# A change to a kernel

A Trainium2 kernel in Tile. Each change is traced through the code before it is run; then its result is given, and at the end why.

## The inputs

From the reference program:

~~~python
D_MODEL = 1024
BATCH = 1
SEQ = 1024
DEPTH = 1
A_HEADS = 4
A_HEAD_DIM = 64
A_WIDTH = A_HEADS * A_HEAD_DIM
IDX_HEADS = 4
IDX_DIM = 64
TOPK_MAX = 256
B_GROUPS = 4
B_WIDTH = 256
B_GROUP_DIM = B_WIDTH // B_GROUPS
CHUNK = 128
C_HEADS = 4
C_HEAD_DIM = 32
C_V_DIM = 2 * C_HEAD_DIM
C_WIDTH = C_HEADS * C_V_DIM
N_BRANCH = 3
D_FF = 4 * D_MODEL
Q_BLOCK = 128
EPS = 1e-6
NEG = -1e30
IN_SIZES = (
    A_WIDTH, A_WIDTH, A_WIDTH,
    IDX_HEADS * IDX_DIM, IDX_DIM, IDX_HEADS,
    2 * B_WIDTH,
    C_HEADS * 2 * C_HEAD_DIM,
    C_HEADS * 2 * C_HEAD_DIM,
    C_WIDTH,
    N_BRANCH * D_MODEL,
)
N_IN = sum(IN_SIZES)
kernel_name = "hybrid_dsa_gmlp_diffattn_gated"
_first_inputs = setup_inputs
_narrow_inputs = setup_inputs
~~~

The reference program's inputs, by name, type and shape:

~~~text
x: float32 [1, 1024, 1024]
attn_norm_g: float32 [1, 1024]
w_in: float32 [1, 1024, 5444]
idx_k_norm_g: float32 [1, 64]
idx_k_norm_b: float32 [1, 64]
sgu_norm_g: float32 [1, 256]
sgu_norm_b: float32 [1, 256]
sgu_w_s: float32 [1, 4, 128, 128]
sgu_b_s: float32 [1, 4, 128]
diff_lambda: float32 [1, 4, 32]
diff_subln_g: float32 [1, 64]
w_branch_a: float32 [1, 256, 1024]
w_branch_b: float32 [1, 256, 1024]
w_branch_c: float32 [1, 256, 1024]
w_out: float32 [1, 1024, 1024]
mlp_norm_g: float32 [1, 1024]
w_ff1: float32 [1, 1024, 4096]
w_ff2: float32 [1, 4096, 1024]
final_norm_g: float32 [1024]
~~~

## The kernel

This version passes the check below. Parts that the changes do not touch are left out, as marked.

~~~python
import math
from contextlib import ExitStack, nullcontext
import concourse.bass as bass
import concourse.tile as tile
from concourse import mybir
from concourse.masks import make_identity
F32 = mybir.dt.float32
F32R = mybir.dt.float32r
BF16 = mybir.dt.bfloat16
F16 = mybir.dt.float16
I32 = mybir.dt.int32
AF = mybir.ActivationFunctionType
ALU = mybir.AluOpType
P = 128
S = 1024
D = 1024
NT = S // P
KC = D // P
D_FF = 4096
TOPK = 256
EPS = 1e-6
NEG = -1e30
LAM_INIT = 0.8 - 0.6 * math.exp(0.0)
INT_MIN = -(2 ** 31)
INT_MAX = 2 ** 31 - 1
GELU_C = math.sqrt(2.0 / math.pi)
O_AQ, O_AK, O_AV, O_IQ, O_IK, O_B, O_CQ, O_CK, O_CV, O_G = (
    0, 256, 512, 768, 1024, 1092, 1604, 1860, 2116, 2372)
IKW = 68
def trunk_kernel(tc, x, attn_g, w_in, ikg, ikb, sgug, sgub, sguw, sgubs, dlam, dsub,
# ... lines 31 to 34 left out
    w_out, w_ff1, w_ff2, out = w_out[0], w_ff1[0], w_ff2[0], out[0]
    with ExitStack() as top:
        cst = top.enter_context(tc.tile_pool(name="cst", bufs=1, reuse_waits="tile"))
        bigctx = top.enter_context(ExitStack())
        wp = bigctx.enter_context(tc.tile_pool(name="wp", bufs=1, reuse_waits="tile", side="right"))
        big = bigctx.enter_context(tc.tile_pool(name="big", bufs=4, reuse_waits="tile", side="right"))
        dram = top.enter_context(tc.tile_pool(name="dram", bufs=1, space=bass.MemoryType.DRAM))
        def dma(dst, src):
            nc.sync.dma_start(dst, src)
        spool = [None]
        def small(shape, name, bufs=4, dtype=F32):
            return spool[0].tile(shape, dtype, name=name, tag=name, bufs=bufs)
        def hi(t):
            return t.bitcast(F32)
        def load_slab(pool, src, k0, c0, kc, nb, bufs):
            br, bh, bl = bufs
            shape = [P, kc, nb]
            sz = "%d" % (kc * nb)
            raw = pool.tile(shape, F32, name="wr", tag="wr" + sz, bufs=br)
            dma(raw, src[k0:k0 + kc * P, c0:c0 + nb].rearrange("(k p) n -> p k n", p=P))
            if bh:
                H = pool.tile(shape, F32R, name="wh", tag="wh" + sz, bufs=bh)
                L = pool.tile(shape, F32R, name="wl", tag="wl" + sz, bufs=bl)
            else:
                HL = pool.tile([P, 2, kc, nb], F32R, name="whl", tag="whl" + sz, bufs=bl)
                H, L = HL[:, 0], HL[:, 1]
            nc.scalar.copy(H, raw)
            nc.gpsimd.tensor_tensor(L, raw, hi(H), op=ALU.subtract)
            return H, L
        def mm(ps, pairs, gate=None):
            n = len(pairs)
            for i, (st, mv) in enumerate(pairs):
                with tc.issue_after(gate()) if gate else nullcontext():
                    nc.tensor.matmul(ps, st, mv, start=(i == 0), stop=(i == n - 1))
        def split_pairs(chunks):
            pairs = []
            for sh, sl, mh, ml in chunks:
                pairs += [(sh, mh), (sh, ml), (sl, mh)]
            return pairs
        W1 = (2, 3, 3)
        ident = cst.tile([P, P], F32, name="ident")
        make_identity(nc, ident)
        nhalf = cst.tile([P, 8], F32, name="nhalf")
        nc.vector.memset(nhalf, -0.5)
        def rstd_of(ms, shape, name):
            r = small(shape, name)
            nc.gpsimd.tensor_tensor(r, ms, nhalf[:, 0:shape[1]], op=ALU.pow)
            return r
        def rms_apply(xt, gbc, dst, junk):
            ssq = small([P, 1], "ssq")
            nc.scalar.activation(junk, xt, AF.Square, accum_out=ssq)
            ms = small([P, 1], "ms")
            nc.vector.tensor_scalar(ms, ssq, 1.0 / D, EPS, op0=ALU.mult, op1=ALU.add)
            r = rstd_of(ms, [P, 1], "rstd")
            return nc.vector.scalar_tensor_tensor(dst, xt, r, gbc, op0=ALU.mult, op1=ALU.mult)
        def to_T(hn, i, TH, TL, tpool):
            half, c = divmod(i, 4)
            for cg in range(2):
                tp = tpool.tile([P, 4, P], F32, name="tp", tag="tp")
                for k in range(4):
                    nc.tensor.transpose(tp[:, k, :], hn[:, (4 * cg + k) * P:(4 * cg + k + 1) * P], ident)
                dH = TH[half][:, 4 * cg:4 * cg + 4, c * P:(c + 1) * P]
                dL = TL[half][:, 4 * cg:4 * cg + 4, c * P:(c + 1) * P]
                nc.scalar.copy(dH, tp)
                nc.vector.tensor_tensor(dL, tp, hi(dH), op=ALU.subtract)
        def big_pair(name):
            Hs = [big.tile([P, 8, 512], F32R, name=name + "H", tag="big") for _ in range(2)]
            Ls = [big.tile([P, 8, 512], F32R, name=name + "L", tag="big") for _ in range(2)]
            return Hs, Ls
        t_g = {z: [dram.tile([P, S], F32, name="t_%s%d" % (z, j)) for j in range(8)] for z in "abc"}
        y_s = {z: [[dram.tile([P, S], F32, name="y_%s%d%d" % (z, l, c)) for c in range(2)] for l in range(2)]
               for z in "abc"}
        hH, hL = big_pair("h")
        with ExitStack() as ph:
            p1 = ph.enter_context(tc.tile_pool(name="p1", bufs=1, reuse_waits="tile"))
            spool[0] = p1
            pss = ph.enter_context(tc.tile_pool(name="pss", bufs=3, space=bass.MemoryType.PSUM))
            pst = ph.enter_context(tc.tile_pool(name="pst", bufs=2, space=bass.MemoryType.PSUM))
            pso = ph.enter_context(tc.tile_pool(name="pso", bufs=1, space=bass.MemoryType.PSUM))
            psm = ph.enter_context(tc.tile_pool(name="psm", bufs=2, space=bass.MemoryType.PSUM))
            def stk(name, dtype=F32R):
                return p1.tile([P, S], dtype, name=name, tag="stk", bufs=6)
            NE = 4
            def ebuf(name, dtype=F32):
                return p1.tile([P, S], dtype, name=name, tag="E", bufs=NE)
            def eu(name, dtype=F32):
                return p1.tile([P, 1088], dtype, name=name, tag="Eu", bufs=2)
            def ring(tag, bufs, n, dt=F32):
                def f(name, shape=(P, n), dtype=dt):
                    return p1.tile(list(shape), dtype, name=name, tag=tag, bufs=bufs)
                return f
# ... lines 126 to 132 left out
            YW = 2176
            def ybuf(name, dtype=F32R):
                return p1.tile([P, YW], dtype, name=name, tag="y", bufs=2)
            def mmps():
                return psm.tile([P, 512], F32, name="mm", tag="mm")
            def spsum():
                return pss.tile([P, 512], F32, name="S", tag="S")
            def load_cols(c0):
                return [load_slab(wp, w_in, 512 * i, c0, 4, 256, W1) for i in range(2)]
            def load_st(c0):
                return load_slab(wp, w_in, 0, c0, 8, P, W1)
            warm = pt("warm", dtype=BF16)
            nc.vector.memset(warm, 1.0)
            wps = pso.tile([P, 512], F32, name="O", tag="O")
            for _ in range(12):
                nc.tensor.matmul(wps, warm[:, 0:P], warm, start=True, stop=True)
            AHEAD = 2
            xts, normed = [], []
            g_bc = stk("g_bc", F32)
            for i in range(NT):
# ... lines 153 to 155 left out
                if i == 0:
# ... lines 157 to 162 left out
                    for s in range(2):
                        raw = wp.tile([P, 4, 256], F32, name="wr", tag="wr1024", bufs=W1[0])
# ... lines 165 to 181 left out
                to_T(xt, i, hH, hL, pst)
            def cols(slabs):
                return {k: (slabs[k // 4][0][:, k % 4, :], slabs[k // 4][1][:, k % 4, :]) for k in range(KC)}
            def tok_chunks(i, ws):
                half, c = divmod(i, 4)
                cs = slice(c * P, (c + 1) * P)
                return [(hH[half][:, k, cs], hL[half][:, k, cs]) + ws[k] for k in range(KC)]
            def tr_chunks(half, w, lo=0):
                H, L = w
                return [(H[:, k, :], L[:, k, :], hH[half][:, k, lo:512], hL[half][:, k, lo:512])
                        for k in range(KC)]
            vscr = {"c": dram.tile([4, P, 8, P], F32, name="cvs"), "a": dram.tile([4, P, 8, P], F32, name="avs")}
            def store_v(ps, key, i):
                vt = st2("vt", (P, 4, 2, 64), F32R)
                pv = ps[:, 0:256].rearrange("p (h e) -> p h e", h=4)
                nc.scalar.copy(vt[:, :, 0, :], pv)
                nc.vector.tensor_tensor(vt[:, :, 1, :], pv, hi(vt[:, :, 0, :]), op=ALU.subtract)
                dma(vscr[key].rearrange("h p k e -> p h k e")[:, :, i, :],
                    hi(vt).rearrange("p h l e -> p h (l e)"))
            ikn = sja("ikn", (P, NT, 64), F32)
            wh_sc = p1.tile([P, NT, 4], F32, name="wh_sc")
            mv = p1.tile([P, NT, 2], F32, name="ikmv")
# ... lines 204 to 213 left out
            cm = p1.tile([P, 2 * S], BF16, name="cm")
# ... lines 215 to 221 left out
            sg_bc = p1.tile([P, 256], F32, name="sg_bc")
            sb_bc = p1.tile([P, 256], F32, name="sb_bc")
            dma(sg_bc, sgug[0].partition_broadcast(P))
            dma(sb_bc, sgub[0].partition_broadcast(P))
            subg = p1.tile([P, 1], F32, name="subg")
# ... lines 227 to 231 left out
            neglam = p1.tile([P, 1], F32, name="neglam")
# ... lines 233 to 236 left out
            wT = p1.tile([P, 4, P], F32, name="wsT")
            tp = pst.tile([P, 4, P], F32, name="tp", tag="tp")
# ... lines 239 to 243 left out
            bsT = p1.tile([P, 4], F32, name="bsT")
            tp = pst.tile([P, 4, P], F32, name="tp", tag="tp")
# ... lines 246 to 257 left out
            for g in range(2):
                tp = pst.tile([P, 4, P], F32, name="tp", tag="tp")
# ... lines 260 to 266 left out
            def new_scr(name):
                return [[dram.tile([P, S], F32, name="%s%d%d" % (name, j, l)) for l in range(2)] for j in range(2)]
            def proj_T(c0, scr, lo0=0, gate=None):
                for jt in range(2):
                    w_ = load_st(c0 + jt * P)
                    for half in range(2):
# ... lines 273 to 276 left out
                        H = st2("stH", (P, 512), F32R)
                        L = st2("stL", (P, 512), F32R)
# ... lines 279 to 290 left out
            QT = list(range(2, NT))
# ... lines 292 to 295 left out
            def cmask(i, n):
                return cm[:, S - P * i:S - P * i + n]
            index_mm = []
            def index_head(h):
                j, r = divmod(h, 2)
                Q = stk("iQ")
# ... lines 302 to 326 left out
            M = {}
            NQ = len(QT)
            ON_ACT = (7, 6)
            thr = p1.tile([P, NQ], F32, name="selthr")
            def to_float(K, tag):
                t = small([P, NQ], "selt", 2, I32)
                f = small([P, NQ], tag, 2, I32)
                nc.vector.tensor_scalar(t, K, 31, INT_MAX, op0=ALU.arith_shift_right, op1=ALU.bitwise_and)
                nc.vector.tensor_tensor(f, K, t, op=ALU.bitwise_xor)
                return f
            def sjunk(i):
                return (sja if i in ON_ACT else sjd)("junk")
            def selection():
                for a, i in enumerate(QT):
                    nc.vector.memset(thr[:, a:a + 1], float(P * (i + 1) - TOPK * (2 if i in ON_ACT else 1)))
                K = small([P, NQ], "selK", 1, I32)
# ... lines 343 to 411 left out
            def pv_pair(Pt, j, V, finish):
                O = pso.tile([P, 256], F32, name="O", tag="O")
                last = 2 * j + 1
                for m_ in range(j + 1):
                    blocks = [(kt, q) for kt in (2 * m_, 2 * m_ + 1) for q in range(2) if kt <= 2 * j + q]
                    w = len(blocks) * P
                    tp = pst.tile([P, 4, P], F32, name="tp", tag="tp")
                    order = sorted(range(len(blocks)), key=lambda b: -blocks[b][1])
                    def tr(b):
                        kt, q = blocks[b]
                        return nc.tensor.transpose(tp[:, b, :], Pt[q][:, kt * P:(kt + 1) * P], ident)
# ... lines 423 to 427 left out
                    H = pt("ptH")
                    L = pt("ptL")
# ... lines 430 to 440 left out
            def softmax_tile(logits, n, mask, scale, name):
                E = ebuf(name)
# ... lines 443 to 456 left out
            def c_attention():
                o_s = [dram.tile([P, 4, 256], F32, name="o_s%d" % g) for g in range(2)]
                scale = 32.0 ** -0.5
                for h in range(4):
# ... lines 461 to 470 left out
                    V = stk("cV")
                    dma(hi(V), vscr["c"][h].rearrange("p k e -> p (k e)"))
                    for j in range(4):
# ... lines 474 to 479 left out
                                def logits(a, b, sub=sub, i=i):
                                    ps = spsum()[:, 0:b - a]
                                    nc.tensor.matmul(ps, Qs[sub][:, i * P:(i + 1) * P], Ks[sub][:, a:b],
                                                     start=True, stop=True)
                                    return ps
# ... lines 485 to 498 left out
                        def finish(O, lo, j=j, h=h, r1s=r1s):
                            oT = oa("oT", (64, 256))
                            nc.vector.tensor_tensor(oT, O[0:64, :], lo, op=ALU.add)
                            tp = pst.tile([P, 4, P], F32, name="tp", tag="tp")
                            for q in range(2):
                                nc.tensor.transpose(tp[:, q, 0:64], oT[:, q * P:(q + 1) * P], ident[0:64, 0:64])
                            ot = oa("ot", (P, 2, 64))
                            for q in range(2):
                                nc.scalar.activation(ot[:, q, :], tp[:, q, 0:64], AF.Copy, scale=r1s[q])
                            dma(o_s[j // 2][:, 2 * (j % 2):2 * (j % 2) + 2, h * 64:(h + 1) * 64], ot)
                        pv_pair(Pt, j, V, finish)
                        yield
                for g in range(2):
                    tps = [pst.tile([P, 4, P], F32, name="tp", tag="tp") for _ in range(2)]
# ... lines 513 to 537 left out
            def sgu():
                def gelu2(ps, dst):
                    sq = g1("gsq")
                    nc.scalar.activation(sq, ps, AF.Square)
                    nc.vector.tensor_scalar(sq, sq, 0.044715, 1.0, op0=ALU.mult, op1=ALU.add)
                    nc.vector.tensor_tensor(sq, sq, ps, op=ALU.mult)
                    nc.scalar.activation(sq, sq, AF.Tanh, scale=GELU_C)
                    nc.vector.scalar_tensor_tensor(dst, sq, 1.0, ps, op0=ALU.add, op1=ALU.mult)
                vs = cols(load_cols(O_B + 256))
                vn_s = [dram.tile([P, 4, 256], F32, name="vn_s%d" % g) for g in range(2)]
# ... lines 548 to 592 left out
            def proj_v(c0, key):
                slabs = cols(load_cols(c0))
                for i in range(NT):
                    ps = mmps()
                    mm(ps[:, 0:256], split_pairs(tok_chunks(i, slabs)))
                    store_v(ps, key, i)
                    yield
            def gate_tile(z, w_, half):
                ps = mmps()
                mm(ps, split_pairs(tr_chunks(half, w_)))
                t = st2("gt")
                nc.scalar.activation(t, ps, AF.Tanh, scale=0.5)
                return t
            def gate_weights(z, j):
                return load_st(O_G + "abc".index(z) * D + j * P)
            EARLY = 4
            def gates(z, n):
                for j in range(n):
                    w_ = gate_weights(z, j)
                    for half in range(2):
                        dma(t_g[z][j][:, half * 512:half * 512 + 512], gate_tile(z, w_, half))
                        yield
            def branch_weights(z, j):
                raw, bH, bL = g1("wr", (P, 2, P)), g1("wh", (P, 2, P), F32R), g1("wl", (P, 2, P), F32R)
                dma(raw, w_br[z][:, j * P:(j + 1) * P].rearrange("(k p) n -> p k n", p=P))
                nc.scalar.copy(bH, raw)
                nc.gpsimd.tensor_tensor(bL, raw, hi(bH), op=ALU.subtract)
                return bH, bL
            def branch_product(t, w_, y, hs):
                (bH, bL), (yH, yL) = w_, y
                ps = mmps()
                mm(ps, split_pairs([(bH[:, k, :], bL[:, k, :], yH[k][:, hs], yL[k][:, hs]) for k in range(2)]))
                nc.vector.scalar_tensor_tensor(t, t, 1.0, ps, op0=ALU.add, op1=ALU.mult)
            def load_y(z, tiles):
                for l in range(2):
                    for c in range(2):
                        dma(hi(tiles[l][c]), y_s[z][l][c])
                return tiles
# ... lines 631 to 657 left out
            def a_attention():
                scale = 64.0 ** -0.5
                for h in range(4):
# ... lines 661 to 668 left out
                    V = stk("aV")
# ... lines 670 to 675 left out
                            def logits(a, b, i=i):
                                ps = spsum()[:, 0:b - a]
                                nc.tensor.matmul(ps, Q[:, i * P:(i + 1) * P], K1[:, a:b], start=True, stop=False)
                                nc.tensor.matmul(ps, Q[0:64, i * P:(i + 1) * P], K2[0:64, a:b],
                                                 start=False, stop=True)
                                return ps
# ... lines 682 to 686 left out
                        def finish(O, lo, j=j, rs=rs, jq=jq):
                            yf = oa("yf", (64, 256))
                            yt = [oa("yt", (64, 256), F32R) for _ in range(2)]
                            nc.vector.tensor_tensor(yf, O[0:64, :], lo, op=ALU.add)
                            nc.scalar.copy(yt[0], yf)
                            nc.vector.tensor_tensor(yt[1], yf, hi(yt[0]), op=ALU.subtract)
                            for l in range(2):
                                dma(y_s["a"][l][jq][rs, j * 256:(j + 1) * 256], hi(yt[l]))
                        pv_pair(Pt, j, V, finish)
                        yield
            def chain(*gens):
                for g in gens:
                    yield from g
            done = set()
            def mark(name):
                done.add(name)
                return
                yield
            def zipped(*gens):
                gens = list(gens)
                while gens:
                    for g in list(gens):
                        if next(g, 0) == 0:
                            gens.remove(g)
                        else:
                            yield
            def step(g, n=1):
                for _ in range(n):
                    if next(g, 0) == 0:
                        return False
                return True
            def run_all(g):
                while next(g, 0) is None:
                    pass
            sel = selection()
            PER, count = 2, [0]
            def gate():
                count[0] += 1
                return index_mm[min(count[0] // PER, len(index_mm) - 1)]
# ... lines 726 to 752 left out
            for raw in raws:
                H, L = [ebuf(nm, F32R).rearrange("p (k n) -> p k n", k=2) for nm in ("waH", "waL")]
# ... lines 755 to 760 left out
            for j in range(8):
                for half in range(2):
# ... lines 763 to 772 left out
                    nc.scalar.activation(dH, t, AF.Copy, scale=0.5)
                    nc.vector.scalar_tensor_tensor(mL[half][:, j, :], t, 0.5, hi(dH), op0=ALU.mult, op1=ALU.subtract)
        with ExitStack() as ph:
            p2 = ph.enter_context(tc.tile_pool(name="p2", bufs=1, reuse_waits="tile"))
            spool[0] = p2
            psm = ph.enter_context(tc.tile_pool(name="psm2", bufs=6, space=bass.MemoryType.PSUM))
            pst = ph.enter_context(tc.tile_pool(name="pst2", bufs=2, space=bass.MemoryType.PSUM))
            def mmps():
                return psm.tile([P, 512], F32, name="mm2", tag="mm2")
            x3 = [p2.tile([P, D], F32, name="x3_%d" % i) for i in range(NT)]
            h2 = [p2.tile([P, 8, 512], F32R, name="h2H%d" % i) for i in range(2)]
            h2L = [p2.tile([P, 8, 512], F32R, name="h2L%d" % i) for i in range(2)]
            gm = p2.tile([P, D], F32, name="gm")
            for i in range(NT):
                dma(x3[i], x[i * P:(i + 1) * P, :])
            dma(gm, mlp_g[0].partition_broadcast(P))
            def wo_pairs(i, slab, k0):
                half, c = divmod(i, 4)
                cs = slice(c * P, (c + 1) * P)
                return split_pairs([(mH[half][:, k0 + k, cs], mL[half][:, k0 + k, cs],
                                     slab[0][:, k, :], slab[1][:, k, :]) for k in range(4)])
            for s in range(4):
                slabs = [load_slab(wp, w_out, 512 * i, s * 256, 4, 256, W1) for i in range(2)]
                banks = [mmps() if i < 6 else pst.tile([P, 512], F32, name="tp2", tag="tp")
                         for i in range(NT)] if s < 3 else None
                if s < 3:
                    for kh in range(2):
                        for i in range(NT):
                            ps = banks[i][:, 0:256]
                            prs = wo_pairs(i, slabs[kh], 4 * kh)
                            for n_, (st_, mv_) in enumerate(prs):
                                nc.tensor.matmul(ps, st_, mv_, start=(kh == 0 and n_ == 0),
                                                 stop=(kh == 1 and n_ == len(prs) - 1))
                for i in range(NT):
                    if s < 3:
                        ps = banks[i][:, 0:256]
                    else:
                        ps = mmps()[:, 0:256]
                        mm(ps, wo_pairs(i, slabs[0], 0) + wo_pairs(i, slabs[1], 4))
                    xs = x3[i][:, s * 256:(s + 1) * 256]
                    nc.vector.tensor_tensor(xs, xs, ps, op=ALU.add)
                    if s == 3:
                        hn = p2.tile([P, D], F32, name="hn", tag="hn", bufs=2)
                        rms_apply(x3[i], gm, hn, hn)
                        to_T(hn, i, h2, h2L, pst)
            first = [load_slab(wp, w_ff1, 512 * i, 0, 4, 256, W1) for i in range(2)]
            def ff1_pairs(slabs, jt, half):
                js = slice(jt * P, (jt + 1) * P)
                return split_pairs([(slabs[k // 4][0][:, k % 4, js], slabs[k // 4][1][:, k % 4, js],
                                     h2[half][:, k, :], h2L[half][:, k, :]) for k in range(KC)])
            ahead = {}
            for half in range(2):
                for jt in range(2):
                    ahead[half, jt] = mmps()
                    mm(ahead[half, jt], ff1_pairs(first, jt, half))
            bigctx.close()
            fp = ph.enter_context(tc.tile_pool(name="fp", bufs=1, reuse_waits="tile", side="right"))
            FG = 4
            NG = D_FF // (FG * P)
            WF = (3, 0, 5)
            for g in range(NG):
                aH = [fp.tile([P, FG, 512], F32R, name="aH", tag="aH", bufs=2) for _ in range(2)]
                aL = [fp.tile([P, FG, 512], F32R, name="aL", tag="aL", bufs=2) for _ in range(2)]
                for s in range(FG // 2):
                    started = g == 0 and s == 0
                    if not started:
                        slabs = [load_slab(fp, w_ff1, 512 * i, g * FG * P + s * 256, 4, 256, WF) for i in range(2)]
                    for half in range(2):
                        for jt in range(2):
                            f = 2 * s + jt
                            if started:
                                ps = ahead[half, jt]
                            else:
                                ps = mmps()
                                mm(ps, ff1_pairs(slabs, jt, half))
                            r = fp.tile([P, 512], F32, name="r", tag="r", bufs=2)
                            nc.scalar.activation(r, ps, AF.Relu)
                            nc.vector.tensor_tensor(r, r, r, op=ALU.mult)
                            dH = aH[half][:, f, :]
                            nc.scalar.copy(dH, r)
                            nc.vector.tensor_tensor(aL[half][:, f, :], r, hi(dH), op=ALU.subtract)
                last = g == NG - 1
                half_ms = []
                if last:
                    dma(gm, fin_g.partition_broadcast(P))
                for s in range(2):
                    slabs = [load_slab(fp, w_ff2, (g * FG + 2 * i) * P, s * 512, 2, 512, WF) for i in range(2)]
                    for i in range(NT):
                        half, c = divmod(i, 4)
                        cs = slice(c * P, (c + 1) * P)
                        ps = mmps()
                        mm(ps, split_pairs([(aH[half][:, k, cs], aL[half][:, k, cs],
                                             slabs[k // 2][0][:, k % 2, :], slabs[k // 2][1][:, k % 2, :])
                                            for k in range(FG)]))
                        xs = x3[i][:, s * 512:(s + 1) * 512]
                        nc.vector.tensor_tensor(xs, xs, ps, op=ALU.add)
                        if not last:
                            continue
                        gs = gm[:, s * 512:(s + 1) * 512]
                        t = p2.tile([P, D], F32, name="fin", tag="hn", bufs=2)
                        ssq = small([P, 1], "ssq%d" % s, NT)
                        nc.scalar.activation(t[:, 0:512], xs, AF.Square, accum_out=ssq)
                        if s == 0:
                            ms0 = small([P, 1], "ms0", NT)
                            nc.vector.tensor_scalar(ms0, ssq, 1.0 / D, EPS, op0=ALU.mult, op1=ALU.add)
                            half_ms.append(ms0)
                            nc.gpsimd.tensor_tensor(xs, xs, gs, op=ALU.mult)
                            continue
                        ms = small([P, 1], "ms")
                        nc.vector.scalar_tensor_tensor(ms, ssq, 1.0 / D, half_ms[i], op0=ALU.mult, op1=ALU.add)
                        xg = t[:, 512:D]
                        nc.vector.tensor_tensor(xg, xs, gs, op=ALU.mult)
                        r = rstd_of(ms, [P, 1], "rstd")
                        nc.scalar.activation(x3[i][:, 0:512], x3[i][:, 0:512], AF.Copy, scale=r)
                        nc.vector.tensor_scalar(xs, xg, r, None, op0=ALU.mult)
                        dma(out[i * P:(i + 1) * P, :], x3[i])
_INS = ["x", "attn_norm_g", "w_in", "idx_k_norm_g", "idx_k_norm_b", "sgu_norm_g", "sgu_norm_b", "sgu_w_s",
        "sgu_b_s", "diff_lambda", "diff_subln_g", "w_branch_a", "w_branch_b", "w_branch_c", "w_out",
        "mlp_norm_g", "w_ff1", "w_ff2", "final_norm_g"]
_OUTS = [((1, S, D), "float32")]
def kernel(**inputs):
# ... lines 894 to 900 left out
    for name in _INS:
        a = _np.ascontiguousarray(inputs[name])
        arrays[f"in_{name}_dram"] = a
        args.append(nc.dram_tensor(f"in_{name}_dram", a.shape, _mybir.dt.from_np(a.dtype), kind="ExternalInput").ap())
    for i, (shape, dtype) in enumerate(_OUTS):
        dt = _mybir.dt.from_np(_np.dtype(dtype))
        args.append(nc.dram_tensor(f"out_{i}_dram", shape, dt, kind="ExternalOutput").ap())
# ... lines 908 to 912 left out
~~~

## The check

Each version is built for the chip and then run in the instruction-level simulator with its race detector on. The run must end, and the outputs must be finite and agree with the reference within bounds. A version can fail by a data race, a semaphore race, a deadlock, NaN or inf, wrong values, a read of memory that it has not written, or a refusal by the build. The simulator fills memory that was never written with NaN and refuses most reads of bytes that still belong to an earlier tile. Tile gives a tile its slot at its first write; tiles of one tag take their slots in the order in which the code first writes them, while other ready work may be reordered; a deadlock over slots is found when the kernel is built.

## Change 1, to the kernel above

~~~diff
--- before.py
+++ after.py
@@ -772,120 +772,267 @@
                     dH = mH[half][:, j, :]
                     nc.scalar.activation(dH, t, AF.Copy, scale=0.5)
                     nc.vector.scalar_tensor_tensor(mL[half][:, j, :], t, 0.5, hi(dH), op0=ALU.mult, op1=ALU.subtract)
+        FF_PAIRS = D_FF // (2 * P)
+        a_s = {n: dram.tile([P, FF_PAIRS, 512], F32, name="a_s%d" % n) for n in range(1, 8)}
+        x3_s = [dram.tile([P, D], F32, name="x3_s%d" % i) for i in range(NT)]
         with ExitStack() as ph:
-            p2 = ph.enter_context(tc.tile_pool(name="p2", bufs=1, reuse_waits="tile"))
-            spool[0] = p2
-            psm = ph.enter_context(tc.tile_pool(name="psm2", bufs=6, space=bass.MemoryType.PSUM))
-            pst = ph.enter_context(tc.tile_pool(name="pst2", bufs=2, space=bass.MemoryType.PSUM))
-            def mmps():
-                return psm.tile([P, 512], F32, name="mm2", tag="mm2")
-            x3 = [p2.tile([P, D], F32, name="x3_%d" % i) for i in range(NT)]
-            h2 = [p2.tile([P, 8, 512], F32R, name="h2H%d" % i) for i in range(2)]
-            h2L = [p2.tile([P, 8, 512], F32R, name="h2L%d" % i) for i in range(2)]
-            gm = p2.tile([P, D], F32, name="gm")
+            pT = ph.enter_context(tc.tile_pool(name="pT", bufs=1, reuse_waits="tile"))
+            AT = [[pT.tile([P, 4, 512], F32, name="AT%d%d" % (h_, g_), tag="t8", bufs=4) for g_ in range(2)]
+                  for h_ in range(2)]
+            with ExitStack() as pw:
+                p2 = pw.enter_context(tc.tile_pool(name="p2", bufs=1, reuse_waits="tile"))
+                spool[0] = p2
+                psm = pw.enter_context(tc.tile_pool(name="psm2", bufs=6, space=bass.MemoryType.PSUM))
+                pst = pw.enter_context(tc.tile_pool(name="pst2", bufs=2, space=bass.MemoryType.PSUM))
+                def mmps():
+                    return psm.tile([P, 512], F32, name="mm2", tag="mm2")
+                x3 = [p2.tile([P, D], F32, name="x3_%d" % i) for i in range(NT)]
+                gm = p2.tile([P, D], F32, name="gm")
+                for i in range(NT):
+                    dma(x3[i], x[i * P:(i + 1) * P, :])
+                dma(gm, mlp_g[0].partition_broadcast(P))
+                def wo_pairs(i, slab, k0):
+                    half, c = divmod(i, 4)
+                    cs = slice(c * P, (c + 1) * P)
+                    return split_pairs([(mH[half][:, k0 + k, cs], mL[half][:, k0 + k, cs],
+                                         slab[0][:, k, :], slab[1][:, k, :]) for k in range(4)])
+                for s in range(4):
+                    slabs = [load_slab(wp, w_out, 512 * i, s * 256, 4, 256, W1) for i in range(2)]
+                    banks = [mmps() if i < 6 else pst.tile([P, 512], F32, name="tp2", tag="tp")
+                             for i in range(NT)] if s < 3 else None
+                    if s < 3:
+                        for kh in range(2):
+                            for i in range(NT):
+                                ps = banks[i][:, 0:256]
+                                prs = wo_pairs(i, slabs[kh], 4 * kh)
+                                for n_, (st_, mv_) in enumerate(prs):
+                                    nc.tensor.matmul(ps, st_, mv_, start=(kh == 0 and n_ == 0),
+                                                     stop=(kh == 1 and n_ == len(prs) - 1))
+                    for i in (range(NT) if s < 3 else (0, 4, 1, 5, 2, 6, 3, 7)):
+                        if s < 3:
+                            ps = banks[i][:, 0:256]
+                        else:
+                            ps = mmps()[:, 0:256]
+                            mm(ps, wo_pairs(i, slabs[0], 0) + wo_pairs(i, slabs[1], 4))
+                        xs = x3[i][:, s * 256:(s + 1) * 256]
+                        nc.vector.tensor_tensor(xs, xs, ps, op=ALU.add)
+                        if s == 3:
+                            dma(x3_s[i], x3[i])
+                            hn = p2.tile([P, D], F32, name="hn", tag="hn", bufs=2)
+                            rms_apply(x3[i], gm, hn, hn)
+                            half, c = divmod(i, 4)
+                            for cg in range(2):
+                                tp = pst.tile([P, 4, P], F32, name="tp", tag="tp")
+                                for k in range(4):
+                                    nc.tensor.transpose(tp[:, k, :], hn[:, (4 * cg + k) * P:(4 * cg + k + 1) * P],
+                                                        ident)
+                                dst = AT[half][cg][:, :, c * P:(c + 1) * P]
+                                if cg == 0:
+                                    nc.scalar.copy(dst, tp)
+                                else:
+                                    nc.vector.tensor_copy(dst, tp)
+            bigctx.close()
+            with ExitStack() as pa:
+                pA = pa.enter_context(tc.tile_pool(name="pA", bufs=1, reuse_waits="tile"))
+                pC = pa.enter_context(tc.tile_pool(name="pC", bufs=1, reuse_waits="tile", side="right"))
+                psA = pa.enter_context(tc.tile_pool(name="psA", bufs=8, space=bass.MemoryType.PSUM))
+                def bank():
+                    return psA.tile([P, 512], F32, name="ff", tag="ff")
+                def split(dst, src, eng, parts):
+                    n = src.shape[1]
+                    for a in range(0, n, n // parts):
+                        s_ = slice(a, a + n // parts)
+                        nc.scalar.copy(dst[:, 0, s_], src[:, s_])
+                        eng.tensor_tensor(dst[:, 1, s_], src[:, s_], hi(dst[:, 0, s_]), op=ALU.subtract)
+                (A11, A12), (A21, A22) = AT
+                tmpS = pA.tile([P, 4, 512], F32, name="tmpS", tag="WS", bufs=3)
+                HS = {n: pC.tile([P, 2, 4, 512], F32R, name="HS%d" % n) for n in range(1, 8)}
+                def half_op(eng, dst, x_, y_, op):
+                    for a in (0, 2):
+                        eng.tensor_tensor(dst[:, a:a + 2], x_[:, a:a + 2], y_[:, a:a + 2], op=op)
+                def token_side():
+                    split(HS[1], A11, nc.vector, 4)
+                    half_op(nc.vector, tmpS, A21, A22, ALU.add)
+                    split(HS[5], tmpS, nc.vector, 2)
+                    half_op(nc.vector, A21, A11, A21, ALU.subtract)
+                    half_op(nc.vector, A11, tmpS, A11, ALU.subtract)
+                    split(HS[6], A11, nc.vector, 2)
+                    split(HS[2], A12, nc.gpsimd, 2)
+                    split(HS[7], A21, nc.vector, 2)
+                    split(HS[4], A22, nc.gpsimd, 2)
+                    half_op(nc.vector, A12, A12, A11, ALU.subtract)
+                    split(HS[3], A12, nc.vector, 2)
+                ORDER = (1, 5, 6, 2, 7, 4, 3)
+                def load_w1(dp):
+                    B = {}
+                    for kh in range(2):
+                        raw = pA.tile([P, 4, 512], F32, name="wraw", tag="wraw", bufs=2)
+                        dma(raw, w_ff1[512 * kh:512 * kh + 512, dp * 512:dp * 512 + 512]
+                            .rearrange("(k p) n -> p k n", p=P))
+                        rv = raw.rearrange("p k (j e n) -> p k j e n", j=2, e=2)
+                        for e in range(2):
+                            B[kh, e] = rv[:, :, :, e, :]
+                    return B
+                def weight_side(B):
+                    def out(src):
+                        W = pA.tile([P, 2, 4, 2, P], F32R, name="WS", tag="WS", bufs=3)
+                        nc.scalar.copy(W[:, 0], src)
+                        nc.gpsimd.tensor_tensor(W[:, 1], src, hi(W[:, 0]), op=ALU.subtract)
+                        return W
+                    T1 = pA.tile([P, 4, 2, P], F32, name="T1", tag="T1")
+                    T2 = pA.tile([P, 4, 2, P], F32, name="T2", tag="T2")
+                    yield out(B[0, 0])
+                    nc.vector.tensor_tensor(T1, B[0, 1], B[0, 0], op=ALU.subtract)
+                    yield out(T1)
+                    nc.vector.tensor_tensor(T2, B[1, 1], T1, op=ALU.subtract)
+                    yield out(T2)
+                    yield out(B[1, 0])
+                    nc.vector.tensor_tensor(B[0, 1], B[1, 1], B[0, 1], op=ALU.subtract)
+                    yield out(B[0, 1])
+                    nc.vector.tensor_tensor(B[1, 0], B[1, 0], T2, op=ALU.subtract)
+                    yield out(B[1, 0])
+                    yield out(B[1, 1])
+                def ev(name):
+                    return pA.tile([P, 512], F32, name=name, tag="ev", bufs=6)
+                def stream():
+                    for dp in range(FF_PAIRS // 2):
+                        B = load_w1(dp)
+                        for n, W in zip(ORDER, weight_side(B)):
+                            yield dp, n, W
+                ws = stream()
+                queue = [next(ws)]
+                token_side()
+                queue += [next(ws)]
+                st = [None, None]
+                for step_ in range(7 * FF_PAIRS // 2):
+                    nxt = next(ws, None)
+                    if nxt is not None:
+                        queue.append(nxt)
+                    dp, n, W = queue.pop(0)
+                    for j in range(2):
+                        if n == 1:
+                            st[j] = dict(a4=pT.tile([P, 4, 512], F32, name="a4", tag="t8", bufs=4),
+                                         b0=bank(), b2=None)
+                        q = st[j]
+                        if n == 5:
+                            q["b2"] = bank()
+                        ps = bank() if n == 2 else q["b2"] if n in (5, 3) else q["b0"]
+                        prs = split_pairs([(W[:, 0, k, j, :], W[:, 1, k, j, :],
+                                            HS[n][:, 0, k, :], HS[n][:, 1, k, :]) for k in range(4)])
+                        for m_, (s_, mv_) in enumerate(prs):
+                            nc.tensor.matmul(ps, s_, mv_, start=(n in (1, 5, 2) and m_ == 0), stop=(m_ == len(prs) - 1),
+                                             skip_group_check=True)
+                        def square(c, idx):
+                            nc.scalar.activation(c, c, AF.Relu)
+                            nc.scalar.activation(q["a4"][:, idx, :], c, AF.Square)
+                        if n in (1, 6, 7):
+                            t = ev("u")
+                            nc.scalar.copy(t, ps)
+                            q[n] = t
+                        if n == 2:
+                            nc.vector.tensor_tensor(q[1], q[1], ps, op=ALU.add)
+                            square(q[1], 0)
+                        elif n == 7:
+                            nc.vector.tensor_tensor(q[7], q[7], q["b2"], op=ALU.add)
+                            square(q[7], 3)
+                        elif n == 4:
+                            t = ev("c21")
+                            nc.scalar.activation(t, ps, AF.Relu)
+                            nc.scalar.activation(q["a4"][:, 2, :], t, AF.Square)
+                        elif n == 3:
+                            nc.vector.tensor_tensor(q[6], q[6], ps, op=ALU.add)
+                            square(q[6], 1)
+                            a4 = q["a4"]
+                            a11, a12, a21, a22 = [a4[:, x_, :] for x_ in range(4)]
+                            s4 = pT.tile([P, 4, 512], F32, name="s4", tag="t8", bufs=4)
+                            pair = 2 * dp + j
+                            nc.vector.tensor_tensor(s4[:, 0, :], a21, a22, op=ALU.add)
+                            nc.vector.tensor_tensor(s4[:, 1, :], s4[:, 0, :], a11, op=ALU.subtract)
+                            nc.vector.tensor_tensor(s4[:, 2, :], a11, a21, op=ALU.subtract)
+                            nc.vector.tensor_tensor(s4[:, 3, :], a12, s4[:, 1, :], op=ALU.subtract)
+                            for n_, src in ((1, a11), (2, a12), (4, a22), (5, s4[:, 0, :]), (6, s4[:, 1, :]),
+                                            (7, s4[:, 2, :]), (3, s4[:, 3, :])):
+                                dma(a_s[n_][:, pair, :], src)
+        with ExitStack() as ph:
+            pB = ph.enter_context(tc.tile_pool(name="pB", bufs=1, reuse_waits="tile"))
+            spool[0] = pB
+            psB = ph.enter_context(tc.tile_pool(name="psB", bufs=8, space=bass.MemoryType.PSUM))
+            x3 = [pB.tile([P, D], F32, name="x3b_%d" % i) for i in range(NT)]
+            gm = pB.tile([P, D], F32, name="gmb")
+            GROUPS = (3, 3, 3, 3, 3, 1)
+            GM = max(GROUPS)
+            ORDER = (1, 2, 6, 5, 7, 3, 4)
+            def wide(name, tag, bufs, G):
+                return pB.tile([P, GM, 512], F32, name=name, tag=tag, bufs=bufs)[:, 0:G]
+            def stream():
+                p0 = 0
+                for g, G in enumerate(GROUPS):
+                    B = {}
+                    for e in range(2):
+                        R = pB.tile([P, GM, 1024], F32, name="w2raw", tag="w2raw%d" % e)[:, 0:G]
+                        src = w_ff2[p0 * 2 * P:(p0 + G) * 2 * P, :].rearrange("(g e p) n -> e p g n", e=2, p=P)
+                        dma(R, src[e])
+                        for d_ in range(2):
+                            B[e, d_] = R[:, :, d_ * 512:(d_ + 1) * 512]
+                    T1, T2 = wide("T1b", "T1b", 1, G), wide("T2b", "T2b", 1, G)
+                    for n in ORDER:
+                        raw = wide("araw", "araw", 3, G)
+                        dma(raw, a_s[n][:, p0:p0 + G, :])
+                        if n == 6:
+                            nc.vector.tensor_tensor(T1, B[0, 1], B[0, 0], op=ALU.subtract)
+                            nc.vector.tensor_tensor(T2, B[1, 1], T1, op=ALU.subtract)
+                        elif n == 7:
+                            nc.vector.tensor_tensor(B[0, 1], B[1, 1], B[0, 1], op=ALU.subtract)
+                        elif n == 4:
+                            nc.vector.tensor_tensor(B[1, 0], B[1, 0], T2, op=ALU.subtract)
+                        src = {1: B[0, 0], 2: B[1, 0], 6: T2, 5: T1, 7: B[0, 1], 3: B[1, 1], 4: B[1, 0]}[n]
+                        both = []
+                        for nm, s_, eng in (("aS", raw, nc.vector), ("w2S", src, nc.gpsimd)):
+                            t = pB.tile([P, 2, GM, 512], F32R, name=nm, tag=nm, bufs=3)[:, :, 0:G]
+                            for i in range(G):
+                                nc.scalar.copy(t[:, 0, i], s_[:, i])
+                                eng.tensor_tensor(t[:, 1, i], s_[:, i], hi(t[:, 0, i]), op=ALU.subtract)
+                            both.append(t)
+                        yield g, G, n, both
+                    p0 += G
+            def final(i):
+                t = pB.tile([P, D], F32, name="fin", tag="fin", bufs=2)
+                rms_apply(x3[i], gm, x3[i], t)
+                dma(out[i * P:(i + 1) * P, :], x3[i])
+            ws = stream()
+            queue = [next(ws), next(ws)]
             for i in range(NT):
-                dma(x3[i], x[i * P:(i + 1) * P, :])
-            dma(gm, mlp_g[0].partition_broadcast(P))
-            def wo_pairs(i, slab, k0):
-                half, c = divmod(i, 4)
-                cs = slice(c * P, (c + 1) * P)
-                return split_pairs([(mH[half][:, k0 + k, cs], mL[half][:, k0 + k, cs],
-                                     slab[0][:, k, :], slab[1][:, k, :]) for k in range(4)])
-            for s in range(4):
-                slabs = [load_slab(wp, w_out, 512 * i, s * 256, 4, 256, W1) for i in range(2)]
-                banks = [mmps() if i < 6 else pst.tile([P, 512], F32, name="tp2", tag="tp")
-                         for i in range(NT)] if s < 3 else None
-                if s < 3:
-                    for kh in range(2):
-                        for i in range(NT):
-                            ps = banks[i][:, 0:256]
-                            prs = wo_pairs(i, slabs[kh], 4 * kh)
-                            for n_, (st_, mv_) in enumerate(prs):
-                                nc.tensor.matmul(ps, st_, mv_, start=(kh == 0 and n_ == 0),
-                                                 stop=(kh == 1 and n_ == len(prs) - 1))
-                for i in range(NT):
-                    if s < 3:
-                        ps = banks[i][:, 0:256]
+                dma(x3[i], x3_s[i])
+            dma(gm, fin_g.partition_broadcast(P))
+            b0, b2 = [None] * 4, [None] * 4
+            while queue:
+                nxt = next(ws, None)
+                if nxt is not None:
+                    queue.append(nxt)
+                g, G, n, (As, Bs) = queue.pop(0)
+                last = g == len(GROUPS) - 1
+                for c in range(4):
+                    if n in (1, 2, 5):
+                        ps = psB.tile([P, 512], F32, name="fo", tag="fo")
+                        if n == 1:
+                            b0[c] = ps
+                        elif n == 5:
+                            b2[c] = ps
                     else:
-                        ps = mmps()[:, 0:256]
-                        mm(ps, wo_pairs(i, slabs[0], 0) + wo_pairs(i, slabs[1], 4))
-                    xs = x3[i][:, s * 256:(s + 1) * 256]
+                        ps = b2[c] if n == 3 else b0[c]
+                    cs = slice(c * P, (c + 1) * P)
+                    prs = split_pairs([(As[:, 0, i, cs], As[:, 1, i, cs], Bs[:, 0, i, :], Bs[:, 1, i, :])
+                                       for i in range(G)])
+                    for m_, (s_, mv_) in enumerate(prs):
+                        nc.tensor.matmul(ps, s_, mv_, start=(n in (1, 2, 5) and m_ == 0), stop=(m_ == len(prs) - 1),
+                                         skip_group_check=True)
+                    t_, d_ = {1: (0, 0), 2: (0, 0), 6: (0, 1), 3: (0, 1), 5: (1, 1), 7: (1, 1), 4: (1, 0)}[n]
+                    xs = x3[4 * t_ + c][:, d_ * 512:(d_ + 1) * 512]
                     nc.vector.tensor_tensor(xs, xs, ps, op=ALU.add)
-                    if s == 3:
-                        hn = p2.tile([P, D], F32, name="hn", tag="hn", bufs=2)
-                        rms_apply(x3[i], gm, hn, hn)
-                        to_T(hn, i, h2, h2L, pst)
-            first = [load_slab(wp, w_ff1, 512 * i, 0, 4, 256, W1) for i in range(2)]
-            def ff1_pairs(slabs, jt, half):
-                js = slice(jt * P, (jt + 1) * P)
-                return split_pairs([(slabs[k // 4][0][:, k % 4, js], slabs[k // 4][1][:, k % 4, js],
-                                     h2[half][:, k, :], h2L[half][:, k, :]) for k in range(KC)])
-            ahead = {}
-            for half in range(2):
-                for jt in range(2):
-                    ahead[half, jt] = mmps()
-                    mm(ahead[half, jt], ff1_pairs(first, jt, half))
-            bigctx.close()
-            fp = ph.enter_context(tc.tile_pool(name="fp", bufs=1, reuse_waits="tile", side="right"))
-            FG = 4
-            NG = D_FF // (FG * P)
-            WF = (3, 0, 5)
-            for g in range(NG):
-                aH = [fp.tile([P, FG, 512], F32R, name="aH", tag="aH", bufs=2) for _ in range(2)]
-                aL = [fp.tile([P, FG, 512], F32R, name="aL", tag="aL", bufs=2) for _ in range(2)]
-                for s in range(FG // 2):
-                    started = g == 0 and s == 0
-                    if not started:
-                        slabs = [load_slab(fp, w_ff1, 512 * i, g * FG * P + s * 256, 4, 256, WF) for i in range(2)]
-                    for half in range(2):
-                        for jt in range(2):
-                            f = 2 * s + jt
-                            if started:
-                                ps = ahead[half, jt]
-                            else:
-                                ps = mmps()
-                                mm(ps, ff1_pairs(slabs, jt, half))
-                            r = fp.tile([P, 512], F32, name="r", tag="r", bufs=2)
-                            nc.scalar.activation(r, ps, AF.Relu)
-                            nc.vector.tensor_tensor(r, r, r, op=ALU.mult)
-                            dH = aH[half][:, f, :]
-                            nc.scalar.copy(dH, r)
-                            nc.vector.tensor_tensor(aL[half][:, f, :], r, hi(dH), op=ALU.subtract)
-                last = g == NG - 1
-                half_ms = []
-                if last:
-                    dma(gm, fin_g.partition_broadcast(P))
-                for s in range(2):
-                    slabs = [load_slab(fp, w_ff2, (g * FG + 2 * i) * P, s * 512, 2, 512, WF) for i in range(2)]
-                    for i in range(NT):
-                        half, c = divmod(i, 4)
-                        cs = slice(c * P, (c + 1) * P)
-                        ps = mmps()
-                        mm(ps, split_pairs([(aH[half][:, k, cs], aL[half][:, k, cs],
-                                             slabs[k // 2][0][:, k % 2, :], slabs[k // 2][1][:, k % 2, :])
-                                            for k in range(FG)]))
-                        xs = x3[i][:, s * 512:(s + 1) * 512]
-                        nc.vector.tensor_tensor(xs, xs, ps, op=ALU.add)
-                        if not last:
-                            continue
-                        gs = gm[:, s * 512:(s + 1) * 512]
-                        t = p2.tile([P, D], F32, name="fin", tag="hn", bufs=2)
-                        ssq = small([P, 1], "ssq%d" % s, NT)
-                        nc.scalar.activation(t[:, 0:512], xs, AF.Square, accum_out=ssq)
-                        if s == 0:
-                            ms0 = small([P, 1], "ms0", NT)
-                            nc.vector.tensor_scalar(ms0, ssq, 1.0 / D, EPS, op0=ALU.mult, op1=ALU.add)
-                            half_ms.append(ms0)
-                            nc.gpsimd.tensor_tensor(xs, xs, gs, op=ALU.mult)
-                            continue
-                        ms = small([P, 1], "ms")
-                        nc.vector.scalar_tensor_tensor(ms, ssq, 1.0 / D, half_ms[i], op0=ALU.mult, op1=ALU.add)
-                        xg = t[:, 512:D]
-                        nc.vector.tensor_tensor(xg, xs, gs, op=ALU.mult)
-                        r = rstd_of(ms, [P, 1], "rstd")
-                        nc.scalar.activation(x3[i][:, 0:512], x3[i][:, 0:512], AF.Copy, scale=r)
-                        nc.vector.tensor_scalar(xs, xg, r, None, op0=ALU.mult)
-                        dma(out[i * P:(i + 1) * P, :], x3[i])
+                    if last and n == 3:
+                        final(c)
+                    elif last and n == 4:
+                        final(4 + c)
 _INS = ["x", "attn_norm_g", "w_in", "idx_k_norm_g", "idx_k_norm_b", "sgu_norm_g", "sgu_norm_b", "sgu_w_s",
         "sgu_b_s", "diff_lambda", "diff_subln_g", "w_branch_a", "w_branch_b", "w_branch_c", "w_out",
         "mlp_norm_g", "w_ff1", "w_ff2", "final_norm_g"]
~~~

### Trace

1. The hunk, in order.
 - New DRAM tiles: `a_s` (n = 1..7, `[P, 16, 512]`) and `x3_s` (8 × `[P, D]`).
 - New pool `pT`, tag `t8`, 4 slots, holding `AT`. The output projection now runs inside `pw` (`p2`, `psm2`, `pst2`), takes rows in the order 0,4,1,5,… for s = 3, saves `x3` and transposes into `AT` without the H/L split.
 - `bigctx.close()`, then pools `pA`, `pC` (right), `psA` (8 banks). Tags: `WS` 3, `wraw` 2, `T1`, `T2`, `ev` 6, seven `HS`.
 - FF1 becomes a seven-product Winograd scheme. It writes `a_s`.
 - The second block, `pB`/`psB`, does FF2 by the same scheme with tags `w2raw0/1`, `T1b`, `T2b`, `araw` 3, `aS` 3, `w2S` 3, `fin` 2. `final` normalises and stores.

2. Projection block. Are all of `AT`'s bytes written before use? `half, c = divmod(i, 4)`, and `dst = AT[half][cg][:, :, c * P:(c + 1) * P]`. Over i = 0..7 and cg = 0, 1 each of the four tiles gets c = 0..3, so all 512 columns of all four k. `x3_s[i]` is stored after the s = 3 add, when s = 0..2 have filled the other columns. Closed.

3. PSUM in that block: 6 + 2 banks. For s < 3 six `mm2` and two `tp` tiles are live; for s = 3 one `mm2` per row and two `tp` tiles. `pw` closes before `psA` opens with 8 banks. VectorE and ScalarE do the evacuation, which the Trainium skill's PSUM page allows, with fp32 results in SBUF.

4. Space in the FF1 block, in bytes. `pT` 4 × 8192 = 32768. `pA`: `WS` 3 × 8192 = 24576, `wraw` 2 × 8192 = 16384, `T1` + `T2` = 8192, `ev` 6 × 2048 = 12288; sum 61440. `pC` 7 × 16384 = 114688. `cst` as printed: 512 + 32 = 544. Total 209440. The Trainium skill's SBUF page gives about 208 KiB usable, leaving about 3,400. Whether unprinted lines place more in `cst` cannot be told. As printed, it fits.

5. Token side. Which matrix reaches each `HS`? HS1 = A11; tmpS = A21 + A22 = S1 gives HS5; `half_op(nc.vector, A21, A11, A21, ALU.subtract)` makes A21 = A11 − A21 = S3; A11 then becomes tmpS − A11 = S2, for HS6. HS2 = A12, HS7 = S3, HS4 = A22, and A12 − S2 = S4 for HS3. The in-place writes follow the `split` reads in the code and Tile tracks the write-after-read. In-place operands coincide exactly, so no partial overlap arises.

6. Weight side. The yields are B11, T1 = B12 − B11, T2 = B22 − T1, B21, T3 = B22 − B12, B21 − T2, B22. `ORDER = (1, 5, 6, 2, 7, 4, 3)` matches each. B12 is overwritten after T1 read it; B21 after its own yield. In `rv`, k stride 512 and j stride 256 merge, so the vector operands stay within three dimensions.

7. FF1 accumulation for one j.
 - n=1: b0 = M1, copied to q[1]. n=5: b2 = M5. n=6: b0 = M1 + M6, copied to q[6].
 - n=2: fresh bank, q[1] + M2 = C11. n=7: b0 = U3, q[7] = U3 + M5 = C22.
 - n=4: b0 = U3 + A22(B21 − T2) = C21. n=3: b2 = M5 + M3, q[6] + b2 = C12.
 These are the Winograd results. Could `start=False` in n = 6 overwrite instead of add? The skill's PSUM page says a matmul without the first flag adds where the bit is set; n = 1's first matmul set every column of the bank and later ones leave it set. Each accumulator owns its bank, so no other `start` clears it. Closed by `st[j] = dict(... b0=bank() ...)`.

8. Does tag `WS` lock up? First writes: W1 (at `queue = [next(ws)]`), tmpS, W5, W6. W6 needs one of three slots; tmpS's last reader is in `token_side()`, already issued. At step 1, W2 can take W1's slot, whose matmuls came at step 0. At the middle trip, queue length 2 plus the new one is 3, and a fourth waits only for an earlier step's matmuls. No cycle.

9. Tags `t8`, `ev` and `ff`. `t8`: AT takes four slots; a4 for j = 0, 1 is first written at n = 2, and AT's last readers are all in `token_side`. Then s4 twice at n = 3; the next dp's a4 waits for dp 0's stores, earlier in the code. `ev`: u1 ×2, u6 ×2, u7 ×2 fill six, but u1 is finished at n = 2, so c21 ×2 at n = 4 has slots. Banks: 2 + 2 + 2 = 6 of 8. `wraw` for dp + 1 waits for readers already issued. 56 steps consume 8 × 7 yields; the last two have `nxt` None.

10. Is `a_s` complete and correctly labelled? `pair = 2 * dp + j` covers 0..15, and the list names n = 1, 2, 4, 5, 6, 7, 3, so every byte is written. Values: s4[0] = S1, s4[1] = S2, s4[2] = S3, s4[3] = S4, stored as 5, 6, 7, 3. Feature column dp·512 + j·256 + e·128 + p equals pair·256 + e·128 + p, which agrees with `"(g e p) n -> e p g n"`. The DRAM tiles are Tile-managed, so the later loads are ordered after the stores.

11. FF2 products. For c: b0 = P1 goes to block (0,0); P2 to (0,0); b0 = P1 + P6 to (0,1); b2 = P5 to (1,1); b0 = U3 to (1,1); b2 = P5 + P3 to (0,1); b0 = U3 + P4' to (1,0). All four blocks are right: C12 = U2 + P5 + P3, C22 = P5 + U3. The overwritten B[0,1] and B[1,0] are each last needed in original form before that: T1 at n = 6 and the copy at n = 2. In-place accumulation after a VectorE read is ordered by Tile on the same PSUM tile.

12. FF2 slots. Groups 3·5 + 1 = 16. `aS`, `w2S`: queue 2 plus one new is 3; the next waits for matmuls already issued. `w2raw0/1` with one slot each wait for the previous group's splits, also earlier. Banks: b0 ×4 and the n = 2 four fill 8; b2's four wait for the n = 2 adds, printed before them. The G = 1 group reads only `[:, 0:G]`, which is what it writes. Space: 32768 + 4096 + 24576 + 12288 + 18432 + 73728 + 8192 = 174080 plus small tiles; it fits.

13. `final`. Rows 0–3 are finished at n = 3 (blocks (0,0) and (0,1) complete) and rows 4–7 at n = 4. `spool[0] = pB` supplies ssq, ms and rstd. `rms_apply(x3[i], gm, x3[i], t)` uses `t` as junk, so `x3` survives until the scale step. `gm` is loaded from `fin_g`.

14. Engine legality: the new gpsimd calls read only SBUF; each new VectorE add takes at most one PSUM input. Numerics: every difference is formed in fp32 and then split H/L with three products, so Winograd's extra rounding is a modest factor, and the top-k selection lies upstream.

15. Weighing: no ordering, slot or algebra fault was found. The riskiest new access is the continued accumulation into `b0` and `b2` after a read, closed by the private banks and `start=(n in (1, 5, 2) and m_ == 0)`. What remains is the space margin of about 3.3 KiB and the builder's acceptance of `skip_group_check`. The forecast is that it passes.

Verdict before the run: it passes the check (chance of passing: 85 in 100).

### Result

The version passed the check. It also gave the right result on a Trainium2 chip.

## Why change 1 passed

A near version deadlocked:

~~~text
DeadlockException: Deadlock detected!
Tile tmpS_9605 (needed by I-9630, InstTensorTensor from kernel.py::852) is waiting for a slot of tag 'wraw' of pool 'pA' (bufs=2); all of that tag's slots are held by wraw_9613, wraw_9615.
Tile WS_9732 (needed by I-9733, InstTensorCopy from kernel.py::879) is waiting for a slot of tag 'WS' (without tag= or offset=, a tile's tag is its name) of pool 'pA' (bufs=3); all of that tag's slots are held by WS_9663, WS_9667, WS_9702.
If the tiles on a line above must be live at the same time, raise bufs= for their tag or give some of them another tag.
  line 1055, in kernel: with _tile.TileContext(nc, schedule_with_timeline_sim=True) as tc:
~~~

From that version to this one:

~~~diff
--- before.py
+++ after.py
@@ -846,5 +846,5 @@
                         eng.tensor_tensor(dst[:, 1, s_], src[:, s_], hi(dst[:, 0, s_]), op=ALU.subtract)
                 (A11, A12), (A21, A22) = AT
-                tmpS = pA.tile([P, 4, 512], F32, name="tmpS", tag="wraw", bufs=2)
+                tmpS = pA.tile([P, 4, 512], F32, name="tmpS", tag="WS", bufs=3)
                 HS = {n: pC.tile([P, 2, 4, 512], F32R, name="HS%d" % n) for n in range(1, 8)}
                 def half_op(eng, dst, x_, y_, op):
@@ -861,6 +861,6 @@
                     split(HS[7], A21, nc.vector, 2)
                     split(HS[4], A22, nc.gpsimd, 2)
-                    half_op(nc.vector, tmpS, A12, A11, ALU.subtract)
-                    split(HS[3], tmpS, nc.vector, 2)
+                    half_op(nc.vector, A12, A12, A11, ALU.subtract)
+                    split(HS[3], A12, nc.vector, 2)
                 ORDER = (1, 5, 6, 2, 7, 4, 3)
                 def load_w1(dp):
~~~

The fragile place is the slot tag of `tmpS`. `queue = [next(ws)]` runs `load_w1` first, so both `wraw` slots are filled before `token_side()` writes `tmpS`. Those two tiles are read until the yields for n = 7 (`out(B[0, 1])`) and n = 3 (`out(B[1, 1])`).

The near version gave `tmpS` the tag `wraw`. The message shows `tmpS_9605` waiting for a slot held by `wraw_9613` and `wraw_9615`, and `WS_9732` waiting on three `WS` tiles. By write order those three are likely the tiles for n = 5, 6 and 2, and `WS_9732` the one for n = 7. The n = 5 tile is released only by matmuls that read `HS[5]`, which is split from `tmpS`. So `tmpS` waits for the raw weights, the weights wait for a `WS` slot, and that slot waits for `tmpS`.

With `tag="WS", bufs=3` the first writes are W1, `tmpS`, W5, W6. `tmpS` finds a free slot, and its readers in `token_side()` wait on no weight tile, so W6 can take its slot. W2 then can take W1's slot after the n = 1 matmuls. The deciding rule, that a tile waits for a slot while all the slots of its tag are held, is shown by the message.

The trace in hindsight. The forecast was right. Step 8 decided it: it listed the first writes of `WS` in code order, found that the last reader of `tmpS` is already issued in `token_side()`, and gave W2 the slot of W1. Step 9 covered `wraw`, whose holders now include only the raw weights.

The recounts agree: 209440 bytes with about 3,400 left, 174080 for the second block, 56 steps, and six of eight banks in the first product loop.

Step 4 rested on left-out lines for the rest of `cst`; the result settles that the version fits. It also settles the builder's acceptance of `skip_group_check`, which step 15 left open, and the numerics of step 14 within the check's bounds.

To carry over. When a temporary shares a slot tag with tiles that a prefetching generator fills first, check that none of the slot holders' remaining readers depends, through another tag's slots, on the temporary itself.
